# Three-layer gated mixing, Fourier and retention network forward pass with feed-forward blocks

A Trainium2 kernel in raw Bass, and a series of changes to it. Each change is traced through the code, then its result is given.

The sync engine streams blocks of 2048 columns into three `raw` slots in the sequence of `ORDER`, weight chunks ("w") and modulation blocks ("a") mixed. The scalar engine copies each weight chunk into `w_hi`, the vector engine subtracts to get `w_lo` or runs `ada` on a modulation block, and one `raw_done` increment for each entry frees its slot. The tensor engine multiplies the high and low parts in three passes into the two `pair` accumulators, sends transposes and small products through the two `tp` buffers as numbered jobs, and collects modulation columns in `adap`. The gpsimd engine computes reciprocal square roots with `ALU.pow` and loads side inputs. Every engine keeps its own program order, and counting semaphores such as `hi_done`, `raw_done`, `w_used`, `tp_done`, `lo_done` and `ada_used` order the engines against each other.

## The inputs

The reference program's inputs, by name, type and shape:

~~~text
x: float32 [1, 256, 1024]
p: float32 [1, 1, 256, 256]
norm_mix_pre: float32 [1, 1024]
w_in: float32 [1, 1024, 8192]
lb_gamma_fwd: float32 [1, 1024]
lb_gamma_bwd: float32 [1, 1024]
hg_norm: float32 [1, 1024]
sg_w: float32 [1, 8, 128, 128]
sg_b: float32 [1, 8, 128]
sg_ln_g: float32 [1, 512]
sg_ln_b: float32 [1, 512]
w_a: float32 [1, 1024, 1024]
w_b: float32 [1, 512, 1024]
w_out: float32 [1, 1024, 1024]
norm_mix_post: float32 [1, 1024]
norm_ffn_pre: float32 [1, 1024]
w_gate: float32 [1, 1024, 2816]
w_up: float32 [1, 1024, 2816]
w_down: float32 [1, 2816, 1024]
norm_ffn_post: float32 [1, 1024]
w_ple: float32 [1, 256, 1024]
w_ple_gate: float32 [1, 1024, 1024]
c_2: float32 [1, 1024]
w_ada_2: float32 [2, 1024, 6144]
b_ada_2: float32 [2, 6144]
norm_mix_g_2: float32 [2, 1024]
norm_ffn_g_2: float32 [2, 1024]
w_fourier_out_2: float32 [1, 1024, 1024]
w_ret_in_2: float32 [1, 1024, 6144]
w_ret_out_2: float32 [1, 2048, 1024]
w_ffn_in_2: float32 [2, 1024, 5632]
w_ffn_out_2: float32 [2, 2816, 1024]
final_norm_g_2: float32 [1024]
w_ada_final_2: float32 [1024, 2048]
b_ada_final_2: float32 [2048]
~~~

## The kernel

This version passes the check below. Parts that the changes do not touch are left out, as marked.

~~~python
from contextlib import ExitStack
import concourse.bass as bass
from concourse import mybir
F32 = mybir.dt.float32
F32R = mybir.dt.float32r
U8 = mybir.dt.uint8
ALU = mybir.AluOpType
ACT = mybir.ActivationFunctionType
AX = mybir.AxisListType
P = 128
S = 256
TT = S // P
D = 1024
KT = D // P
FF = 2816
FT = FF // P
HEADS = 8
HH = HEADS // 2
RH = 4
RV = 512
EPS = 1e-6
TINY = 1.1754943508222875e-38
WARM = 30
RAW = 3
WS = 4
GROUPS = FT // 2
STAGES = [("zu", 2), ("zv", 2), ("qa", 2), ("fa", 2), ("ba", 2), ("zi", 4), ("zg", 4),
          ("qb", 2), ("fb", 2), ("bb", 2), ("ga", 4), ("gb", 4), ("wb", 2), ("wa", 4),
          ("wout", 4), ("ffn0", 2 * GROUPS), ("down0", GROUPS), ("ple", 1), ("pleg", 4),
          ("fo", 4), ("ffn1", 2 * GROUPS), ("down1", GROUPS), ("rva", 4), ("rq", 4), ("rk", 4), ("rvb", 4),
          ("rg", 8), ("ro", 8), ("ffn2", 2 * GROUPS), ("down2", GROUPS)]
W0 = {}
NW = 0
for _name, _n in STAGES:
    W0[_name] = NW
    NW += _n
WIDE = 2
PEELED = 3
NADA = 56
def ffn_adas(name):
    return [W0[name] + 2 * j - 1 for j in range(PEELED, GROUPS)]
ADA_TICKS = [3, 4, 5, 6, 7, 18]
ADA_TICKS += ffn_adas("ffn0") + [W0["down0"] + j for j in range(6)]
ADA_TICKS += ffn_adas("ffn1") + [W0["down1"] + j for j in range(4)]
ADA_TICKS += [W0["rva"] + 2, W0["rva"] + 3, W0["rq"], W0["rq"] + 2, W0["rk"]]
ADA_TICKS += [W0["rvb"] + j for j in range(4)] + [W0["rg"] + 7, W0["ro"], W0["ro"] + 1]
ADA_TICKS += ffn_adas("ffn2") + [W0["down2"] + j for j in range(4)]
assert len(ADA_TICKS) == NADA
ADA_AT = {w: a for a, w in enumerate(ADA_TICKS)}
ADA_STATIC = {w: a for w, a in ADA_AT.items() if not any(w in ffn_adas(f) for f in ("ffn0", "ffn1", "ffn2"))}
def stream_order():
    order = [("w", w) for w in range(WS)]
    for w in range(NW):
        if w + WS < NW:
            order.append(("w", w + WS))
        if w in ADA_AT:
            order.append(("a", ADA_AT[w]))
    return order
ORDER = stream_order()
AT_RAW = {c: n for n, c in enumerate(ORDER)}
NRAW = len(ORDER)
COLS = {}
NCOL = 0
for _name, _n in [("mix_pre", 8), ("ffn_pre", 8), ("mix_g", 16), ("ffn_g", 16), ("fin_g", 8),
                  ("c", 8), ("gamma", 16), ("sg_b", 8), ("b_ada", 112)]:
    COLS[_name] = NCOL
    NCOL += _n
def plan_psum():
    use, u = {}, 0
    for name, n in [("zu", 1), ("zv", 1), ("qa", 1), ("fa", 1), ("ba", 1), ("zi", 2), ("zg", 2),
                    ("qb", 1), ("fb", 1), ("bb", 1), ("ga", 2), ("gb", 2), ("wb", 2), ("wa", 2),
                    ("wout", 2), ("ffn0", GROUPS), ("down0", 2), ("ple", 2), ("pleg", 2),
                    ("fo", 2), ("ffn1", GROUPS), ("down1", 2), ("rva", 2), ("rq", 2), ("rk", 2), ("rvb", 2),
                    ("rg", 4), ("ro", 2), ("ffn2", GROUPS), ("down2", 2)]:
        use[name] = u
        u += n
    jobs, release, split, counts, splits, k = {}, [], {}, {}, 0, 0
    table = [("norm0", 4, "norm"), ("sgu", 2, "sgu_read"), ("pa", 16, "p_copied"),
             ("offa", 2, "off_copied"), ("pva", 2, "pv_read"), ("tb", 2, "split"), ("pb", 16, "p_copied"),
             ("offb", 2, "off_copied"), ("pvb", 2, "pv_read"), ("ta", 4, "split"),
             ("tm", 4, "split"), ("norm1", 4, "norm"),
             ("h0", WIDE, "split"), ("rows0", 2, "row_copied"), ("tx", 4, "split"),
             ("norm2", 2, "norm"), ("dft1", 4, "split"), ("norm2b", 2, "norm"), ("dft1b", 4, "split"), ("dft2", 4, "split"),
             ("norm3", 4, "norm"), ("h1", WIDE, "split"), ("rows1", 2, "row_copied"),
             ("norm4", 4, "norm"), ("sc", 4, "sc_read"), ("rows2", 2, "row_copied"),
             ("av", 8, "av_read"), ("ty", 8, "split"), ("norm5", 4, "norm"),
             ("h2", WIDE, "split"), ("rows3", 2, "row_copied"), ("norm6", 4, "fin_read")]
    for name, n, kind in table:
# ... lines 89 to 101 left out
USE, JOB, RELEASE, SPLIT = plan_psum()
def tile_job(name, t):
    return JOB["norm2b"] if name == "norm2" and t else JOB[name] + 2 * t
RQ = {}
NRQ = 0
# ... lines 107 to 110 left out
SS = {q: n + 1 for n, q in enumerate(RQ[name] + t for name, k in [
    ("norm0", 2), ("mix", 4), ("ffn", 2), ("norm2", 2), ("norm3", 2), ("norm4", 2), ("norm5", 2), ("norm6", 2)]
    for t in range(k))}
def program(nc, stream, x, pT, cols, rows, sg_wT, masks, ident, dft, rot, decay, outT):
    with ExitStack() as ctx:
        base = (nc.sbuf_base + 255) // 256 * 256
        def sb(name, kb, shape, dt=F32):
            return nc.alloc_sbuf_tensor_at(name, shape, dt, offset=int(base + kb * 1024))
# ... lines 119 to 182 left out
        pair = [ctx.enter_context(nc.psum_tensor(f"pair{i}", [P, 2, 512], F32)) for i in range(2)]
        tp = [ctx.enter_context(nc.psum_tensor(f"tp{i}", [P, 512], F32)) for i in range(2)]
        adap = ctx.enter_context(nc.psum_tensor("adap", [P, 512], F32))
        sems = {}
        def sem(name):
            if name not in sems:
                sems[name] = ctx.enter_context(nc.semaphore(name))
            return sems[name]
# ... lines 191 to 244 left out
        y_done = sem("y_done")
        def colv(name, i, n=1):
            return col[:, COLS[name] + i:COLS[name] + i + n]
        def at_least(eng, s, value, per=0, i=None):
# ... lines 249 to 254 left out
        def wait_evac(eng, use, passes=None):
            at_least(eng, evac[use % 2], use // 2 + 1, 1, passes)
        block = ctx.enter_context(nc.Block())
        @block.sync
        def _(sp):
# ... lines 260 to 263 left out
            for n in range(RAW):
                sp.dma_start(raw[:, n, :], stream[n]).then_inc(landed[n], 16)
            turns = NRAW // RAW
            with sp.Fori(1, turns) as i:
                for n in range(RAW):
                    sp.wait_ge(raw_done, i * RAW + (n + 1 - RAW))
                    sp.dma_start(raw[:, n, :], stream[i * RAW + n]).then_inc(landed[n], 16)
            for n in range(turns * RAW, NRAW):
                sp.wait_ge(raw_done, n + 1 - RAW)
                sp.dma_start(raw[:, n % RAW, :], stream[n]).then_inc(landed[n % RAW], 16)
            for j in range(4):
                t, half = j // 2, j % 2
# ... lines 276 to 280 left out
        def _(pool):
            g = nc.gpsimd
            g.memset(ones[:], 1.0)
            g.memset(expo[:], -0.5).then_inc(consts, 1)
            pool.dma_start(sgw[:], sg_wT).then_inc(sgu_in, 16)
            pool.dma_start(lnrow[:, 0, :], rows[0:1, 0:512].to_broadcast([P, 512])).then_inc(sgu_in, 16)
            pool.dma_start(lnrow[:, 1, :], rows[0:1, 512:1024].to_broadcast([P, 512])).then_inc(sgu_in, 16)
            pool.dma_start(hgrow[:].rearrange("p a b -> p (a b)"), rows[1:2, :].to_broadcast([P, D])).then_inc(hg_in, 16)
            pool.dma_start(mskf[:], masks).then_inc(hg_in, 16)
            pool.wait_ge(consts, 1)
            def rsqrt(q, n=1, w=1):
                for r in range(q, q + n):
                    pool.wait_ge(ms_done, r + 1)
                    g.tensor_tensor(st[:, r, 2, 0:w], st[:, r, 1, 0:w], expo[:, 0:w], ALU.pow).then_inc(rstd_done, 1)
            def key_updates(half):
                for lv in range(1, 8):
                    h = 1 << (lv - 1)
                    v = [a[:].rearrange("p a (b two h) -> p (a b) two h", two=2, h=h) for a in (kf, kb, tf, tb)]
                    nb = HH * S // (2 * h)
                    pool.wait_ge(hg_staged, 8 * half + lv + 1)
                    if lv == 1:
                        pool.wait_ge(hg_qupd, 8 * half + 1)
                    else:
                        pool.wait_ge(hg_tot, 6 * half + lv - 1)
                    g.tensor_tensor(v[0][:, :, 0, :], v[0][:, :, 0, :], v[2][:, :, 1, 0:1].to_broadcast([P, nb, h]), ALU.mult)
                    g.tensor_tensor(v[1][:, :, 1, :], v[1][:, :, 1, :], v[3][:, :, 0, 0:1].to_broadcast([P, nb, h]), ALU.mult).then_inc(hg_kupd, 1)
            rsqrt(RQ["norm0"], 2)
            rsqrt(RQ["ln"], 2)
            key_updates(0)
            for half in range(2):
                wait_evac(pool, USE["zg"] + half)
                if half == 0:
                    pool.wait_ge(hg_in, 32)
                z = zg[:, :, half * 512:(half + 1) * 512]
                g.tensor_tensor(z, z, hgrow[:, half:half + 1, :].to_broadcast([P, TT, 512]), ALU.mult).then_inc(zg_done, 1)
            rsqrt(RQ["pva"], 2, 4)
            key_updates(1)
            rsqrt(RQ["pvb"], 2, 4)
            pool.wait_ge(tp_done, JOB["ta"] + 4)
            pool.dma_start(prow[:].rearrange("p a b -> p (a b)"),
                           rows[2:4, :].rearrange("(o a) b -> o (a b)", o=1).to_broadcast([P, 2 * D])).then_inc(prow_in, 16)
            for t in range(TT):
                pool.wait_ge(tp_done, JOB["tm"] + 2 * t + 2)
                pool.dma_start(xres[:, t, :], x[:, t, :]).then_inc(x_again[t], 16)
            pool.wait_ge(merged, 2)
            pool.dma_start(praw[:], pT).then_inc(p_in, 16)
            rsqrt(RQ["mix"], 4)
            rsqrt(RQ["ffn"], 2)
            pool.wait_ge(w_used, W0["down0"] + GROUPS)
            pool.dma_start(csr[:], dft).then_inc(dft_in, 16)
            rsqrt(RQ["norm2"], 2)
            rsqrt(RQ["norm3"], 2)
            pool.wait_ge(tp_done, JOB["rows1"] + 2)
            pool.dma_start(dt[:], decay).then_inc(decay_in, 16)
            pool.dma_start(rt[:], rot).then_inc(rot_in, 16)
            rsqrt(RQ["norm4"], 2)
            rsqrt(RQ["av"], 8)
            rsqrt(RQ["norm5"], 2)
            rsqrt(RQ["norm6"], 2)
        @block.tensor
        def _(pe):
            def passes(a, b):
                return [(a[1], b[0]), (a[0], b[0]), (a[0], b[1])]
            wsp = (w_hi, w_lo)
            def wait_chunk(w, i=None):
                at_least(pe, raw_done, AT_RAW["w", w] + 1, 6, i)
            def claim_pair(use, i=None):
                if use >= 2:
                    wait_evac(pe, use - 2, i)
            def claim(k):
                if k >= 2:
                    name, value = RELEASE[k - 2]
                    pe.wait_ge(sem(name), value)
# ... lines 354 to 367 left out
            def wide(w, use, i=None):
                for c in range(2):
                    wide_chunk(w + c, use, c, i)
# ... lines 371 to 417 left out
            def tiles(a):
                return lambda part, k, t: a[part][:, k, t * P:(t + 1) * P]
            def turn(k, srcs):
# ... lines 421 to 423 left out
                mm.then_inc(tp_done, 1)
            def ada(a, i=None):
                at_least(pe, raw_done, AT_RAW["a", a] + 1, 6, i)
                for half in range(2):
                    n = 2 * a + half
                    dst = adap[:, n:n + 1] if i is None else adap[:, bass.ds(i * 4 + n, 1)]
                    for b in range(2):
                        mm = pe.matmul(dst, acc[:, a % 2, b, half * P:(half + 1) * P], ones[:, 0:1],
                                       start=(b == 0), stop=(b == 1))
                mm.then_inc(ada_used, 1)
            def ada_after(w):
                if w - 2 in ADA_STATIC:
                    ada(ADA_STATIC[w - 2])
# ... lines 437 to 443 left out
            def wait_split(name, n):
                pe.wait_ge(lo_done, SPLIT[JOB[name]] + n)
# ... lines 446 to 452 left out
            def ffn(name, jobs, norm, split):
                w, use, k, a = W0[name], USE[name], JOB[jobs], ADA_AT[ffn_adas(name)[0]]
                def hidden(j):
                    wait_evac(pe, use + j)
                    turn(k + j, [prod[:, j % 2, t, m * P:(m + 1) * P] for m in range(2) for t in range(TT)])
                turned_head(w, use, norm, split)
                hidden(0)
                for c in range(2):
                    feat(w + 4 + c, use + 2, c)
                hidden(1)
                with pe.Fori(0, (GROUPS - PEELED) // 2) as i:
                    for v in range(2):
                        j = PEELED + v
                        for c in range(2):
                            feat(w + 2 * j + c, use + j, c, i)
                        ada(a + v, i)
# ... lines 469 to 489 left out
            def across(half):
# ... lines 491 to 493 left out
                for s in range(2):
# ... lines 495 to 500 left out
                    mm.then_inc(tp_done, 1)
            def values(half):
                pe.wait_ge(sem("p_copied"), 16 * half + 16)
                pe.wait_ge(sem("off_copied"), 2 * half + 2)
                for t in range(TT):
                    k = JOB["pva" if half == 0 else "pvb"] + t
                    claim(k)
                    for hd in range(HH):
                        for s in range(2):
                            mm = pe.matmul(tp[k % 2][:, hd * P:(hd + 1) * P], at[:, s, hd, t * P:(t + 1) * P],
                                           vv[:, s, (HH * half + hd) * P:(HH * half + hd + 1) * P],
                                           start=(s == 0), stop=(s == 1))
                    mm.then_inc(tp_done, 1)
# ... lines 514 to 621 left out
            def turn_head(hd):
                pe.wait_ge(y_done, hd + 1)
                for t in range(TT):
                    turn(JOB["ty"] + 2 * hd + t, [gg[:, t, (4 * hd + k) * P:(4 * hd + k + 1) * P] for k in range(4)])
            for c in range(8):
                wide_chunk(W0["rg"] + c, USE["rg"] + c // 2, c % 2)
                ada_after(W0["rg"] + c)
                if c == 0:
                    wait_evac(pe, USE["rvb"])
                    wait_evac(pe, USE["rvb"] + 1)
                    pe.wait_ge(sem("sc_read"), RH)
                if c < RH:
# ... lines 634 to 651 left out
        def _(act):
            sc = nc.scalar
            def split_hi(w, i=None):
# ... lines 655 to 658 left out
                if w >= WS:
                    at_least(act, w_used, w - WS + 1, 4, i)
                sc.activation(w_hi[:, w % WS, :], raw[:, n % RAW, :], ACT.Copy).then_inc(hi_done, 1)
            def tick(w, i=None):
                split_hi(w + WS, i)
            def pair_ready(w, i=None):
                at_least(act, w_used, w + 1, 4, i)
            def evacuate(dst, use, func, scale=1.0, last=True):
                ins = sc.activation(dst, pair[use % 2][:], func, scale=scale)
                if last:
                    ins.then_inc(evac[use % 2], 1)
            def hi(k, dst, src=None, i=None):
                if src is None:
                    at_least(act, tp_done, k + 1, 2, i)
                    src = tp[k % 2][:]
                sc.activation(dst, src, ACT.Copy).then_inc(t_hi, 1)
            def norm_squares(q, t, n_x):
                act.wait_ge(x_ready, n_x) if n_x else act.wait_ge(x_in[t], 16)
                sc.activation(xn[:, t, :], xres[:, t, :], ACT.Square, accum_out=st[:, q, 0, 0:1]).then_inc(ss_done, 1)
# ... lines 678 to 691 left out
            def turned(k, dst, q, t):
                hi(k, dst[0][:, 4 * q:4 * q + 4, t * P:(t + 1) * P], _four(tp[k % 2][:], k))
            def turned_tile(name, dst, t):
                for q in range(2):
                    turned(JOB[name] + 2 * t + q, dst, q, t)
            def _four(a, k):
                act.wait_ge(tp_done, k + 1)
                return a.rearrange("p (k s) -> p k s", k=4)
# ... lines 700 to 730 left out
            def ffn(name, jobs):
                w, use, k, n0 = W0[name], USE[name], JOB[jobs], (GROUPS - WIDE) * int(name[-1])
                def gate(j, i=None):
                    pair_ready(w + 2 * j + 1, i)
                    if j == WIDE:
                        act.wait_ge(tp_done, k + 1)
                    elif j > WIDE:
                        at_least(act, hid_done, n0 + j - WIDE, 2, i)
                    sc.activation(prod[:, j % 2, :, :], pair[(use + j) % 2][:, :, 0:256], ACT.Silu).then_inc(silu_done, 1)
                def hidden_hi(j, i=None):
                    wait_evac(act, use + j, i)
                    dst = gt[0][:, 2 * j:2 * j + 2, :] if i is None else gt[0][:, bass.ds(i * 4 + 2 * j, 2), :]
                    sc.activation(dst, prod[:, j % 2, :, :], ACT.Copy).then_inc(hid_hi, 1)
                for j in range(WIDE):
                    gate(j)
                    if j:
                        hi(k, gt[0][:, 0:2, :], _two(tp[k % 2][:], k))
                    tick(w + 2 * j)
                    tick(w + 2 * j + 1)
                for j in range(WIDE, PEELED):
                    gate(j)
                    hidden_hi(j)
                    hi(k + 1, gt[0][:, 2:4, :], _two(tp[(k + 1) % 2][:], k + 1))
                    tick(w + 2 * j)
                    tick(w + 2 * j + 1)
                with act.Fori(0, (GROUPS - PEELED) // 2) as i:
                    for j in range(PEELED, PEELED + 2):
                        gate(j, i)
                        hidden_hi(j, i)
                        tick(w + 2 * j, i)
                        tick(w + 2 * j + 1, i)
            def _two(a, k):
                act.wait_ge(tp_done, k + 1)
                return a.rearrange("p (a b) -> p a b", a=2)
# ... lines 765 to 772 left out
            for w in range(WS):
                split_hi(w)
            sc.activation(ca[:], colv("c", 0, 8), ACT.Silu).then_inc(ca_done, 1)
            norm_his("norm0", 1)
            act.wait_ge(lb_e, 1)
# ... lines 778 to 812 left out
            def boundary(w, q, name, n_x):
                norm_squares(q, 0, n_x)
                tick(w - 3)
                norm_his(name, 0)
                tick(w - 2)
                tick(w - 1)
                norm_squares(q + 1, 1, n_x + 1)
                tick(w)
                norm_his(name, 1)
# ... lines 822 to 873 left out
            for t in range(TT):
# ... lines 875 to 881 left out
                if t:
                    tick(W0["ple"])
                turned_tile("tx", ht, t)
            act.wait_ge(dft_in, 16)
            act.wait_ge(w_used, W0["ple"] + 1)
# ... lines 887 to 889 left out
            def dft_his(name, t, groups):
                for gr in groups:
                    hi(JOB[name] + gr, tt[0][:, t, gr, :])
            for t in range(TT):
                if t == 0:
                    act.wait_ge(half_ready, 6)
                else:
                    pair_ready(w)
                sc.activation(gsig[:, t, :].rearrange("p (a b) -> p a b", a=2), pair[(USE["pleg"] + t) % 2][:],
                              ACT.Sigmoid).then_inc(evac[(USE["pleg"] + t) % 2], 1)
                if t:
                    dft_his("dft1", 0, (0, 1))
                norm_squares(RQ["norm2"] + t, t, 5 + t)
                if t:
                    dft_his("dft1", 0, (2, 3))
                norm_his("norm2", t)
                if t == 0:
                    tick(w - 3)
            dft_his("dft1b", 1, range(4))
            for c in (w - 2, w - 1, w):
                tick(c)
            for gr in range(4):
                k = JOB["dft2"] + gr
                act.wait_ge(tp_done, k + 1)
                hi(k, ht[0][:, 2 * gr:2 * gr + 2, :], tp[k % 2][:].rearrange("p (a b) -> p a b", a=2))
            boundary(W0["fo"] + 3, RQ["norm3"], "norm3", 7)
            ffn("ffn1", "h1")
            for w in range(W0["down1"], W0["down1"] + GROUPS - 4):
                if w == W0["down1"] + 4:
                    gate_rows("rows1", grow[1])
                tick(w)
            boundary(W0["down1"] + GROUPS - 1, RQ["norm4"], "norm4", 9)
            def values(name, gr):
                c = gr % 2
                tick(W0[name] + 2 * c)
                pair_ready(W0[name] + 2 * c + 1)
                evacuate(vr[:, :, gr * RV:(gr + 1) * RV], USE[name] + c, ACT.Copy)
                tick(W0[name] + 2 * c + 1)
            values("rva", 0)
            values("rva", 1)
            for w in range(W0["rq"], W0["rvb"]):
                tick(w)
            values("rvb", 2)
            values("rvb", 3)
            def head_his(hd):
                for t in range(TT):
                    turned(JOB["ty"] + 2 * hd + t, gt, hd, t)
            gate_rows("rows2", grow[0])
            for gr in range(4):
# ... lines 939 to 947 left out
                tick(W0["rg"] + 2 * gr + 1)
            tick(W0["ro"])
            head_his(3)
            for w in range(W0["ro"] + 1, W0["ro"] + 4):
                tick(w)
            boundary(W0["ro"] + 7, RQ["norm5"], "norm5", 11)
            ffn("ffn2", "h2")
            for w in range(W0["down2"], W0["down2"] + GROUPS - 1):
                if w == W0["down2"] + 3:
                    gate_rows("rows3", grow[1])
                tick(w)
            for t in range(TT):
                norm_squares(RQ["norm6"] + t, t, 13 + t)
        @block.vector
        def _(dve):
            v = nc.vector
            steps = [0]
            def link(ins):
                steps[0] += 1
                ins.then_inc(step, 1)
                dve.wait_ge(step, steps[0])
            def as_f32(a):
                return a.bitcast(F32)
            whi32 = as_f32(w_hi[:])
            ht32, gt32, tt32 = as_f32(ht[0][:]), as_f32(gt[0][:]), as_f32(tt[0][:])
            def split_lo(w, i=None):
                if w >= NW:
                    return
                n = AT_RAW["w", w]
                at_least(dve, hi_done, w + 1, 4, i)
                v.tensor_tensor(w_lo[:, w % WS, :], raw[:, n % RAW, :], whi32[:, w % WS, :],
                                ALU.subtract).then_inc(raw_done, 1)
            def ada(a, i=None):
                n = AT_RAW["a", a]
                at_least(dve, landed[n % RAW], 16 * (n // RAW + 1), 32, i)
                if a >= 2:
                    at_least(dve, ada_used, a - 1, 2, i)
                for k in range(KT):
                    src, dst = raw[:, n % RAW, k * 256:(k + 1) * 256], acc[:, a % 2, k % 2, :]
                    if k < 2:
                        ins = v.tensor_scalar(dst, src, ca[:, k:k + 1], None, ALU.mult)
                    else:
                        at_least(dve, ada_step, 7 * a + k - 1, 14, i)
                        ins = v.scalar_tensor_tensor(out=dst, in0=src, scalar=ca[:, k:k + 1], in1=dst,
                                                     op0=ALU.mult, op1=ALU.add)
                    ins.then_inc(raw_done if k == KT - 1 else ada_step, 1)
            def tick(w, i=None):
                split_lo(w + WS, i)
                if w in ADA_STATIC:
                    ada(ADA_STATIC[w])
            def ready(use, t, w, halves):
                if t == 0:
# ... lines 1000 to 1002 left out
            def mean_square(q):
                dve.wait_ge(ss_done, SS[q])
                v.tensor_scalar(st[:, q, 1, 0:1], st[:, q, 0, 0:1], 1.0 / D, EPS, ALU.mult, ALU.add).then_inc(ms_done, 1)
                dve.wait_ge(rstd_done, q + 1)
            def two(a):
                return a.rearrange("p (a b) -> p a b", a=2)
# ... lines 1009 to 1025 left out
            def norm_jobs(name, t, scale, shift=None):
                scaled(name, t, scale, shift, lambda k, half: hb[:, k % 2, :])
                for half in range(2):
                    k = tile_job(name, t) + half
                    dve.wait_ge(norm_read, RELEASE[k][1])
                    dve.wait_ge(t_hi, SPLIT[k] + 1)
                    where = (slice(None), slice(4 * half, 4 * half + 4), slice(t * P, (t + 1) * P))
                    v.tensor_tensor(ht[1][where], hb[:, k % 2, :].rearrange("p (k s) -> p k s", k=4), ht32[where],
                                    ALU.subtract).then_inc(lo_done, 1)
            def lo(k, dst, hi32, src, i=None):
                at_least(dve, t_hi, SPLIT[k] + 1, 2, i)
                v.tensor_tensor(dst, src, hi32, ALU.subtract).then_inc(lo_done, 1)
            def turned(k, dst, hi32, q, t):
                where = (slice(None), slice(4 * q, 4 * q + 4), slice(t * P, (t + 1) * P))
                lo(k, dst[1][where], hi32[where], tp[k % 2][:].rearrange("p (k s) -> p k s", k=4))
            def turned_tile(name, dst, hi32, t):
                for q in range(2):
                    turned(JOB[name] + 2 * t + q, dst, hi32, q, t)
            def post(q, t, use, row):
                mean_square(q)
                p = (use + t) % 2
                v.scalar_tensor_tensor(out=two(xn[:, t, :]), in0=pair[p][:], scalar=st[:, q, 2, 0:1], in1=two(row),
                                       op0=ALU.mult, op1=ALU.mult).then_inc(evac[p], 1)
                wait_evac(dve, use + t)
                v.tensor_tensor(xres[:, t, :], xres[:, t, :], xn[:, t, :], ALU.add).then_inc(x_ready, 1)
            def gated_post(t, use, w, halves, row, rows):
# ... lines 1052 to 1056 left out
                v.tensor_tensor(xres[:, t, :], xres[:, t, :], xn[:, t, :], ALU.add).then_inc(x_ready, 1)
            def mod_columns(a, b, used):
                dve.wait_ge(ada_used, used)
                link(v.tensor_tensor(mod[:, a:b], adap[:, a:b], colv("b_ada", a, b - a), ALU.add))
            def mod_scale(n, at_col, gain):
                link(v.scalar_tensor_tensor(out=moda[:, n, :], in0=mod[:, at_col:at_col + 8], scalar=1.0, in1=gain,
                                            op0=ALU.add, op1=ALU.mult))
            def gate_diagonals(at_col, read=None, dg=dg):
                if read is not None:
                    dve.wait_ge(tp_done, read)
                for m in range(KT):
                    ins = v.tensor_scalar(dg[:, m, :], idn[:], mod[:, at_col + m:at_col + m + 1], None, ALU.mult)
                ins.then_inc(dg_done, 1)
            def ffn(name, jobs):
                w, use, k, n0 = W0[name], USE[name], JOB[jobs], int(name[-1])
                def gate(j, i=None):
                    at_least(dve, silu_done, GROUPS * n0 + j + 1, 2, i)
                    v.tensor_tensor(prod[:, j % 2, :, :], prod[:, j % 2, :, :], pair[(use + j) % 2][:, :, 256:512],
                                    ALU.mult).then_inc(evac[(use + j) % 2], 1)
                def hidden_lo(j, i=None):
                    where = slice(2 * j, 2 * j + 2) if i is None else bass.ds(i * 4 + 2 * j, 2)
                    at_least(dve, hid_hi, (GROUPS - WIDE) * n0 + j - WIDE + 1, 2, i)
                    v.tensor_tensor(gt[1][:, where, :], prod[:, j % 2, :, :], gt32[:, where, :],
                                    ALU.subtract).then_inc(hid_done, 1)
                def turned_lo(j):
                    lo(k + j, gt[1][:, 2 * j:2 * j + 2, :], gt32[:, 2 * j:2 * j + 2, :],
                       tp[(k + j) % 2][:].rearrange("p (a b) -> p a b", a=2))
                for j in range(WIDE):
                    gate(j)
                    if j:
                        turned_lo(0)
                    tick(w + 2 * j)
                    tick(w + 2 * j + 1)
                for j in range(WIDE, PEELED):
                    gate(j)
                    tick(w + 2 * j)
                    hidden_lo(j)
                    turned_lo(1)
                    tick(w + 2 * j + 1)
                with dve.Fori(0, (GROUPS - PEELED) // 2) as i:
                    for j in range(PEELED, PEELED + 2):
                        ada(ADA_AT[w + 2 * j - 1], i)
                        gate(j, i)
                        tick(w + 2 * j, i)
                        hidden_lo(j, i)
                        tick(w + 2 * j + 1, i)
# ... lines 1103 to 1175 left out
            gamma = colv("gamma", 0, 16)
            v.tensor_tensor(lbt[:, 0, :], gamma, gamma, ALU.subtract).then_inc(lb_e, 1)
            dve.wait_ge(lb_e, 2)
            link(v.reciprocal(lbt[:, 2, :], lbt[:, 1, :]))
# ... lines 1180 to 1198 left out
            def gate_positions():
                for t in range(TT):
                    k = JOB["sgu"] + t
                    dve.wait_ge(tp_done, k + 1)
                    v.tensor_tensor(vg[:, t, :].rearrange("p (a b) -> p a b", a=8), tp[k % 2][:].rearrange("p (a b) -> p a b", a=8),
                                    colv("sg_b", 0, 8).unsqueeze(2).to_broadcast([P, 8, 64]), ALU.add).then_inc(sem("sgu_read"), 1)
                    dve.wait_ge(sem("sgu_read"), t + 1)
                    v.tensor_tensor(u[:, t, :], u[:, t, :], vg[:, t, :], ALU.mult).then_inc(b_out, 1)
# ... lines 1207 to 1245 left out
            merge(0)
            turned_tile("tm", ht, ht32, 0)
            tick(W0["wa"])
            tick(W0["wa"] + 1)
            merge(1)
            turned_tile("tm", ht, ht32, 1)
            tick(W0["wa"] + 2)
            tick(W0["wa"] + 3)
            dve.wait_ge(prow_in, 16)
            w = W0["wout"]
            for t in range(TT):
                dve.wait_ge(x_again[t], 16)
                post(RQ["mix"] + 2 * t, t, USE["wout"], prow[:, 0, :])
                norm(RQ["mix"] + 2 * t + 1, t, w + 2 if t else None)
                if t:
                    tick(w + 3)
                norm_jobs("norm1", t, colv("ffn_pre", 0, 8))
                if t == 0:
                    tick(w)
                    tick(w + 1)
            ffn("ffn0", "h0")
            mod_columns(0, 24, 14)
            mod_scale(0, 8, colv("mix_g", 0, 8))
            gate_diagonals(16)
            w = W0["down0"]
            for c in range(GROUPS - 4):
                tick(w + c)
                if c == 0:
                    dve.wait_ge(pt_hi, 1)
                    v.tensor_tensor(pt[1][:], praw[:], as_f32(pt[0][:]), ALU.subtract).then_inc(pt_done, 1)
            post(RQ["ffn"], 0, USE["down0"], prow[:, 1, :])
            tick(w + GROUPS - 4)
            tick(w + GROUPS - 3)
            post(RQ["ffn"] + 1, 1, USE["down0"], prow[:, 1, :])
            turned_tile("tx", ht, ht32, 0)
            tick(w + GROUPS - 2)
            tick(w + GROUPS - 1)
            tick(W0["ple"])
            turned_tile("tx", ht, ht32, 1)
            dve.wait_ge(cs_hi, 1)
            v.tensor_tensor(cs[1][:], csr[:], as_f32(cs[0][:]), ALU.subtract).then_inc(cs_done, 1)
            w = W0["pleg"] + 3
            def dft_los(name, t, groups):
                for gr in groups:
                    k = JOB[name] + gr
                    lo(k, tt[1][:, t, gr, :], tt32[:, t, gr, :], tp[k % 2][:])
# ... lines 1292 to 1296 left out
                v.tensor_tensor(xres[:, t, :], xres[:, t, :], xn[:, t, :], ALU.add).then_inc(x_ready, 1)
                if t:
                    dft_los("dft1", 0, (1,))
                norm(RQ["norm2"] + t, t)
                if t:
                    dft_los("dft1", 0, (2, 3))
                norm_jobs("norm2", t, moda[:, 0, :], mod[:, 0:8])
                if t == 0:
                    tick(w - 3)
            dft_los("dft1b", 1, range(4))
            for c in (w - 2, w - 1, w):
                tick(c)
            for gr in range(4):
                k = JOB["dft2"] + gr
                lo(k, ht[1][:, 2 * gr:2 * gr + 2, :], ht32[:, 2 * gr:2 * gr + 2, :], tp[k % 2][:].rearrange("p (a b) -> p a b", a=2))
            mod_columns(24, 40, 20)
            mod_scale(1, 32, colv("ffn_g", 0, 8))
            def boundary(w, use, halves, row, rows, q, name, scale, shift):
                gated_post(0, use, w, halves, row, rows)
                norm(q, 0)
                norm_jobs(name, 0, scale, shift)
                tick(w - 3)
                tick(w - 2)
                gated_post(1, use, w, halves, row, rows)
                norm(q + 1, 1, w - 1)
                tick(w)
                norm_jobs(name, 1, scale, shift)
            boundary(W0["fo"] + 3, USE["fo"], 7, grow[0][:], 2, RQ["norm3"], "norm3", moda[:, 1, :], mod[:, 24:32])
            ffn("ffn1", "h1")
            mod_columns(40, 48, 28)
            gate_diagonals(40, JOB["rows0"] + 2)
            for w in range(W0["down1"], W0["down1"] + GROUPS - 4):
                tick(w)
            mod_columns(48, 64, 32)
            mod_scale(2, 56, colv("mix_g", 8, 8))
            boundary(W0["down1"] + GROUPS - 1, USE["down1"], 8, grow[1][:], 4, RQ["norm4"], "norm4", moda[:, 2, :], mod[:, 48:56])
            for c in range(4):
                tick(W0["rva"] + c)
            dve.wait_ge(rot_in, 16)
            for n, name in enumerate(("rq", "rk")):
                dst = qr if n == 0 else kr
                for m in range(2):
                    tick(W0[name] + 2 * m)
                    use = USE[name] + m
                    dve.wait_ge(w_used, W0[name] + 2 * m + 2)
                    src = pair[use % 2][:].rearrange("p a (x s) -> p (a x) s", x=2)
                    if n or m:
                        dve.wait_ge(rot_done, 2 * n + m)
                    v.tensor_tensor(rab[:, 0, :, :], src, rt[:, 0:1, :].to_broadcast([P, 4, S]), ALU.mult)
                    v.tensor_tensor(rab[:, 1, :, :], src, rt[:, 1:2, :].to_broadcast([P, 4, S]), ALU.mult).then_inc(evac[use % 2], 1)
                    wait_evac(dve, use)
                    c, d = [rab[:, y, :, :].rearrange("p (a x) s -> p a x s", x=2) for y in range(2)]
                    v.tensor_tensor(dst[:, 2 * m:2 * m + 2, 0, :], c[:, :, 0, :], d[:, :, 1, :], ALU.subtract)
                    v.tensor_tensor(dst[:, 2 * m:2 * m + 2, 1, :], d[:, :, 0, :], c[:, :, 1, :], ALU.add).then_inc(rot_done, 1)
                    tick(W0[name] + 2 * m + 1)
            mod_columns(64, 72, 37)
            gate_diagonals(64, None, dgb)
            dve.wait_ge(decay_in, 16)
            for c in range(4):
                tick(W0["rvb"] + c)
                for hd in ((), (0,), (1, 2), (3,))[c]:
                    k = JOB["sc"] + hd
                    dve.wait_ge(tp_done, k + 1)
                    v.tensor_tensor(ar[:, hd, :, :], tp[k % 2][:].rearrange("p (a b) -> p a b", a=2), dt[:, hd, :, :],
                                    ALU.mult).then_inc(sem("sc_read"), 1)
            def gated_head(hd):
                dve.wait_ge(sem("av_read"), 2 * hd + 2)
                wait_evac(dve, USE["rg"] + hd)
                for t in range(TT):
                    z = gg[:, t, hd * RV:(hd + 1) * RV]
                    ins = v.tensor_tensor(z, z, yr[t][:, hd * RV:(hd + 1) * RV], ALU.mult)
                ins.then_inc(y_done, 1)
            def head_los(hd):
                for t in range(TT):
                    turned(JOB["ty"] + 2 * hd + t, gt, gt32, hd, t)
            dve.wait_ge(sem("sc_read"), RH)
            for c in range(8):
                tick(W0["rg"] + c)
                if c < RH:
                    for t in range(TT):
                        k, q = JOB["av"] + 2 * c + t, RQ["av"] + 2 * c + t
                        dve.wait_ge(tp_done, k + 1)
                        link(v.bn_stats(bn[:, t, :], tp[k % 2][:]))
                        link(v.bn_aggr(mv[:, t, :], bn[:, t, :]))
                        v.tensor_scalar(st[:, q, 1, 0:1], mv[:, t, 1:2], EPS, None, ALU.add).then_inc(ms_done, 1)
                    for t in range(TT):
                        k, q = JOB["av"] + 2 * c + t, RQ["av"] + 2 * c + t
                        dve.wait_ge(rstd_done, q + 1)
                        v.tensor_scalar(yr[t][:, c * RV:(c + 1) * RV], tp[k % 2][:], mv[:, t, 0:1], st[:, q, 2, 0:1],
                                        ALU.subtract, ALU.mult).then_inc(sem("av_read"), 1)
                if c == 4:
                    gated_head(0)
                    gated_head(1)
                if c == 5:
                    head_los(0)
                if c == 6:
                    head_los(1)
                    gated_head(2)
                    gated_head(3)
                    head_los(2)
            tick(W0["ro"])
            head_los(3)
            for w in range(W0["ro"] + 1, W0["ro"] + 4):
                tick(w)
            mod_columns(72, 88, 44)
            mod_scale(3, 80, colv("ffn_g", 8, 8))
            boundary(W0["ro"] + 7, USE["ro"], 9, grow[0][:], 6, RQ["norm5"], "norm5", moda[:, 3, :], mod[:, 72:80])
            ffn("ffn2", "h2")
            mod_columns(88, 96, 52)
            gate_diagonals(88)
            for w in range(W0["down2"], W0["down2"] + GROUPS - 1):
                tick(w)
            mod_columns(96, 112, NADA)
            mod_scale(4, 104, colv("fin_g", 0, 8))
            for t in range(TT):
                gated_post(t, USE["down2"], W0["down2"] + GROUPS - 1, 10, grow[1][:], 8)
                norm(RQ["norm6"] + t, t)
                scaled("norm6", t, moda[:, 4, :], mod[:, 96:104], lambda k, half: outb[:, k - JOB["norm6"], :])
def kernel(**inputs):
    import numpy as np
    import concourse.bacc as bacc
    from concourse.bass_utils import run_bass_kernel_spmd
    def get(name):
        return np.ascontiguousarray(inputs[name])
    def deep(w, n):
        k, cols = w.shape
        kt = 2048 // n
        a = w.reshape(k // (kt * P), kt, P, cols // n, n)
        return a.transpose(3, 0, 2, 1, 4).reshape(-1, P, 2048)
# ... lines 1426 to 1431 left out
    def outer(w):
        return w.reshape(-1, 2, P, D).transpose(0, 2, 1, 3).reshape(-1, P, 2048)
# ... lines 1434 to 1436 left out
    for name, n in (("q", 1024), ("f", 1024), ("b", 1024), ("zi", 1024), ("zg", 1024), ("zu", 512), ("zv", 512),
                    ("ga", 1024), ("gb", 1024)):
        z[name] = w_in[:, off:off + n]
        off += n
    ri, fi, fo = get("w_ret_in_2")[0], get("w_ffn_in_2"), get("w_ffn_out_2")
    parts = {
        "zu": deep(z["zu"], 512), "zv": deep(z["zv"], 512),
        "zi": deep(z["zi"], 512), "zg": deep(z["zg"], 512), "ga": deep(z["ga"], 512), "gb": deep(z["gb"], 512),
        "wa": outer(get("w_a")[0]), "wb": outer(get("w_b")[0]), "wout": outer(get("w_out")[0]),
        "ffn0": gate_up(get("w_gate")[0], get("w_up")[0]), "down0": outer(get("w_down")[0]),
        "ple": outer(get("w_ple")[0]), "pleg": outer(get("w_ple_gate")[0]), "fo": outer(get("w_fourier_out_2")[0]),
        "ffn1": gate_up(fi[0][:, :FF], fi[0][:, FF:]), "down1": outer(fo[0]),
        "rq": deep(ri[:, 0:1024], 256), "rk": deep(ri[:, 1024:2048], 256),
# ... lines 1450 to 1459 left out
    def columns(a):
        return a.reshape(-1, P).T
# ... lines 1462 to 1495 left out
    for name, a in arrays.items():
        arrays[name] = a = np.ascontiguousarray(a)
        args.append(nc.dram_tensor(name, a.shape, mybir.dt.from_np(a.dtype), kind="ExternalInput").ap())
    args.append(nc.dram_tensor("outT", (KT, P, S), F32, kind="ExternalOutput").ap())
# ... lines 1500 to 1503 left out
~~~

## The check

Each version is built for the chip and then run in the instruction-level simulator with its race detector on. The run must end, and the outputs must be finite and agree with the reference within bounds. A version can fail by a data race (a PSUM bank conflict among them), a semaphore race, a deadlock, NaN or inf, wrong values, a read of memory that it has not written, or a refusal by the build. The simulator fills memory that was never written with NaN and refuses most reads of bytes that still belong to an earlier tile.

## Change 1, to the kernel above

This one passes the check and is taken as given; a later change starts from it.

~~~diff
--- before.py
+++ after.py
@@ -48,6 +48,8 @@
 assert len(ADA_TICKS) == NADA
 ADA_AT = {w: a for a, w in enumerate(ADA_TICKS)}
 ADA_STATIC = {w: a for w, a in ADA_AT.items() if not any(w in ffn_adas(f) for f in ("ffn0", "ffn1", "ffn2"))}
+NORMED = {"norm1": W0["wout"] + 3, "norm3": W0["fo"] + 3, "norm4": W0["down1"] + GROUPS - 1, "norm5": W0["ro"] + 7}
+POOL_LO = [w + 1 + j for w in NORMED.values() for j in range(2)]
 def stream_order():
     order = [("w", w) for w in range(WS)]
     for w in range(NW):
@@ -304,6 +306,17 @@
                         pool.wait_ge(hg_tot, 6 * half + lv - 1)
                     g.tensor_tensor(v[0][:, :, 0, :], v[0][:, :, 0, :], v[2][:, :, 1, 0:1].to_broadcast([P, nb, h]), ALU.mult)
                     g.tensor_tensor(v[1][:, :, 1, :], v[1][:, :, 1, :], v[3][:, :, 0, 0:1].to_broadcast([P, nb, h]), ALU.mult).then_inc(hg_kupd, 1)
+            def split_los(w):
+                for c in (w + 1, w + 2):
+                    n = AT_RAW["w", c]
+                    pool.wait_ge(hi_done, c + 1)
+                    pool.wait_ge(raw_done, n)
+                    g.tensor_tensor(w_lo[:, c % WS, :], raw[:, n % RAW, :], w_hi[:, c % WS, :].bitcast(F32),
+                                    ALU.subtract).then_inc(raw_done, 1)
+            def norm_rsqrts(name):
+                rsqrt(RQ[name])
+                split_los(NORMED[name])
+                rsqrt(RQ[name] + 1)
             rsqrt(RQ["norm0"], 2)
             rsqrt(RQ["ln"], 2)
             key_updates(0)
~~~

## Change 2, to the kernel above

~~~diff
--- before.py
+++ after.py
@@ -1402,9 +1402,10 @@
             mod_scale(3, 80, colv("ffn_g", 8, 8))
             boundary(W0["ro"] + 7, USE["ro"], 9, grow[0][:], 6, RQ["norm5"], "norm5", moda[:, 3, :], mod[:, 72:80])
             ffn("ffn2", "h2")
-            mod_columns(88, 96, 52)
+            tick(W0["down2"])
+            mod_columns(88, 96, 48)
             gate_diagonals(88)
-            for w in range(W0["down2"], W0["down2"] + GROUPS - 1):
+            for w in range(W0["down2"] + 1, W0["down2"] + GROUPS - 1):
                 tick(w)
             mod_columns(96, 112, NADA)
             mod_scale(4, 104, colv("fin_g", 0, 8))
~~~

The change runs the first down2 tick before mod_columns(88, 96) and gate_diagonals(88), and lowers the awaited ada_used count from 52 to 48. Two things are to be checked: whether adap columns 88 to 95 are final and safe to read once ada_used is 48, and whether tick(W0["down2"]) can finish before dg_done is raised for rows3.

`ada(a)` writes adap columns 2a and 2a + 1, so columns 88 to 95 come from ada(44) to ada(47) and are final at `ada_used` 48. The bank is another matter. `W0["down2"]` is 171, and its tick runs ada(52) before the read. The last step of ada(52) raises `raw_done` to 176 chunks plus 53 modulation blocks, 229. That is exactly what tensor's ada(52) awaits before writing columns 104 and 105. Vector's adap read comes after the raise, so that wait does not hold the matmuls back until the read is over.

`tick(W0["down2"])` itself awaits `hi_done` 176 and `ada_used` 51. Scalar raises the former in the first trip of its down2 loop, and reaches `gate_rows("rows3", grow[1])` only at `W0["down2"] + 3`. Neither queue asks for `dg_done` on this way.

The values read are final, but `adap` is a single 2 KiB bank. The Trainium skill ("PSUM — Partial Sum Buffer") makes a vector read beside a tensor write in one bank and quadrant a collision, disjoint columns included. Read and write are unordered.

Verdict: it fails with a data race.

Result: the version failed with a data race.

~~~text
PsumBankConflict: PSUM bank conflict (core 0): PE WRITE(adap) and the earlier DVE READ(adap) both use PSUM bank 6, partitions 0-31, and nothing orders them: the earlier instruction is DVE instruction #1139 and engine PE is only synchronized with DVE instructions through #1138. Two engines may not access one 2048-byte PSUM bank within the same 32-partition quadrant at the same time, reads included and whether or not their bytes overlap (here partitions 0-127 on DVE and 0-127 on PE): the bank is one single-ported RAM per partition and the hardware does not arbitrate. On trn2 the NEFF runs to completion and NRT reports TRAINIUM_NC_ERROR_TYPE_PSUM_COLLISION (NRT_EXEC_COMPLETED_WITH_ERR, code 1004), a colliding read can return corrupted data and a colliding Activation or DVE write is mostly dropped; measured for every pairing of a PE write, an Activation read or write and a DVE read or write in one block, clean across quadrants and across banks. Order the two with a semaphore wait, or put them on different banks. (neuron-cc's scheduler fences such pairs, in a pass concourse does not run; Tile serializes the accesses to each PSUM bank.)
[cut]
~~~

## Change 3, to the kernel above

~~~diff
--- before.py
+++ after.py
@@ -1323,10 +1323,11 @@
                 norm_jobs(name, 1, scale, shift)
             boundary(W0["fo"] + 3, USE["fo"], 7, grow[0][:], 2, RQ["norm3"], "norm3", moda[:, 1, :], mod[:, 24:32])
             ffn("ffn1", "h1")
-            mod_columns(40, 48, 28)
-            gate_diagonals(40, JOB["rows0"] + 2)
             for w in range(W0["down1"], W0["down1"] + GROUPS - 4):
                 tick(w)
+                if w == W0["down1"]:
+                    mod_columns(40, 48, 24)
+                    gate_diagonals(40, JOB["rows0"] + 2)
             mod_columns(48, 64, 32)
             mod_scale(2, 56, colv("mix_g", 8, 8))
             boundary(W0["down1"] + GROUPS - 1, USE["down1"], 8, grow[1][:], 4, RQ["norm4"], "norm4", moda[:, 2, :], mod[:, 48:56])
~~~

The change moves mod_columns(40, 48) and gate_diagonals(40) to after the first down1 tick, and lowers the awaited ada_used count from 28 to 24. Two things are to be checked: whether the first down1 tick can complete without the dg_done increment that now follows it, and whether adap columns 40 to 47 are final and safe to read once ada_used is 24.

`tick(W0["down1"])`, with `W0["down1"]` 106, awaits `hi_done` 111 for chunk 110, then `landed` and `ada_used` 27 for ada(28). Scalar issues the copy of chunk 110 in the first trip of its own down1 loop and calls `gate_rows("rows1", grow[1])` only at `W0["down1"] + 4`. Neither queue asks for `dg_done` on the way to that tick.

Columns 40 to 47 are written by ada(20) to ada(23), two columns each, so they are final at `ada_used` 24. The split of chunk 110 also sits behind `w_used` 107, the use of chunk 106, which places ada(27) of ffn1 before the read. ada(28) is not placed. Its vector half, now ahead of the read, raises `raw_done` to 111 chunks plus 29 modulation blocks, 140, and tensor's ada(28) awaits just that before it writes columns 56 and 57.

So that write and vector's read of columns 40 to 47 are unordered in the single bank of `adap`. The Trainium skill ("PSUM — Partial Sum Buffer") states that such a pair collides even at different addresses.

Verdict: it fails with a data race.

Result: the version failed with a data race.

~~~text
PsumBankConflict: PSUM bank conflict (core 0): PE WRITE(adap) and the earlier DVE READ(adap) both use PSUM bank 6, partitions 0-31, and nothing orders them: the earlier instruction is DVE instruction #714 and engine PE is only synchronized with DVE instructions through #713. Two engines may not access one 2048-byte PSUM bank within the same 32-partition quadrant at the same time, reads included and whether or not their bytes overlap (here partitions 0-127 on DVE and 0-127 on PE): the bank is one single-ported RAM per partition and the hardware does not arbitrate. On trn2 the NEFF runs to completion and NRT reports TRAINIUM_NC_ERROR_TYPE_PSUM_COLLISION (NRT_EXEC_COMPLETED_WITH_ERR, code 1004), a colliding read can return corrupted data and a colliding Activation or DVE write is mostly dropped; measured for every pairing of a PE write, an Activation read or write and a DVE read or write in one block, clean across quadrants and across banks. Order the two with a semaphore wait, or put them on different banks. (neuron-cc's scheduler fences such pairs, in a pass concourse does not run; Tile serializes the accesses to each PSUM bank.)
[cut]
~~~

## Change 4, to the kernel above

~~~diff
--- before.py
+++ after.py
@@ -1369,6 +1369,8 @@
             def head_los(hd):
                 for t in range(TT):
                     turned(JOB["ty"] + 2 * hd + t, gt, gt32, hd, t)
+            mod_columns(64, 72, 36)
+            gate_diagonals(64, None, dgb)
             dve.wait_ge(sem("sc_read"), RH)
             for c in range(8):
                 tick(W0["rg"] + c)
@@ -1402,9 +1404,10 @@
             mod_scale(3, 80, colv("ffn_g", 8, 8))
             boundary(W0["ro"] + 7, USE["ro"], 9, grow[0][:], 6, RQ["norm5"], "norm5", moda[:, 3, :], mod[:, 72:80])
             ffn("ffn2", "h2")
-            mod_columns(88, 96, 52)
+            tick(W0["down2"])
+            mod_columns(88, 96, 48)
             gate_diagonals(88)
-            for w in range(W0["down2"], W0["down2"] + GROUPS - 1):
+            for w in range(W0["down2"] + 1, W0["down2"] + GROUPS - 1):
                 tick(w)
             mod_columns(96, 112, NADA)
             mod_scale(4, 104, colv("fin_g", 0, 8))
~~~

The change adds mod_columns(64, 72, 36) and gate_diagonals(64, None, dgb) before the rg loop, and runs the first down2 tick before mod_columns(88, 96), which now awaits 48. Two things are to be checked: whether adap columns 88 to 95 are final once ada_used is 48, and whether dgb is written only while unread, with dg_done matching the counts its waiters expect.

`ada(a)` writes columns 2a and 2a + 1, so columns 88 to 95 are final at `ada_used` 48. The tick ahead of that read also lets tensor's ada(52) write columns 104 and 105 of the same bank unordered. That fault lies behind ffn2, much later in vector's queue.

`gate_diagonals(64, None, dgb)` after the rk loop remains, so dgb is now filled twice and `dg_done` gains an increment. In the table two rows2 jobs, fed by dgb, follow four sc jobs; `claim` frees their buffers at `sc_read` 3 and 4, which vector raises before the new lines. Vector's highest `tp_done` wait there is `JOB["sc"] + 4`. The rows2 jobs raise the next two counts, and `read` is None, so vector overwrites dgb beside tensor's read.

The second pass computes the same products, from columns that are final at 36; the race detector refuses the unordered write whatever its values. The new adap read also lacks an order against ada(39), but tensor issues that after the matmuls of chunk 133, so dgb is met first.

Verdict: it fails with a data race.

Result: the version failed with a data race.

~~~text
RaceCondition: Single-core race (core 0)
WRITE(dgb_100) without proper synchronization with prior op READ(dgb_100) which is PE instruction #5231, but this WRITE is only synchronized with PE instructions through #5230.
Prior Instruction I-4829 :  PE Matmult wait:S[sc_read]>=3 out=[dt.float32@tp0_set:[[512, 128], [1, 512]]] in=[dt.float32@dgb_100_set:[[1024, 128], [1, 512]], dt.float32@ones_59_set:[[128, 128], [1, 128]]] start_tensor_calc=True stop_tensor_calc=True tile_size=(128, 128) tile_position=(0, 0)  update:S[tp_done]++1
[cut]
~~~

## Change 5, on top of change 1

~~~diff
--- before.py
+++ after.py
@@ -919,12 +919,11 @@
                 if t == 0:
                     tick(w - 3)
             dft_his("dft1b", 1, range(4))
-            for c in (w - 2, w - 1, w):
-                tick(c)
             for gr in range(4):
                 k = JOB["dft2"] + gr
-                act.wait_ge(tp_done, k + 1)
-                hi(k, ht[0][:, 2 * gr:2 * gr + 2, :], tp[k % 2][:].rearrange("p (a b) -> p a b", a=2))
+                hi(k, ht[0][:, 2 * gr:2 * gr + 2, :], _two(tp[k % 2][:], k))
+                if gr != 2:
+                    tick(w - 2 + (gr + 1) // 2)
             boundary(W0["fo"] + 3, RQ["norm3"], "norm3", 7)
             ffn("ffn1", "h1")
             for w in range(W0["down1"], W0["down1"] + GROUPS - 4):
@@ -983,6 +982,9 @@
                 return a.bitcast(F32)
             whi32 = as_f32(w_hi[:])
             ht32, gt32, tt32 = as_f32(ht[0][:]), as_f32(gt[0][:]), as_f32(tt[0][:])
+            def after_pool(n):
+                if ORDER[n - 1] in [("w", w) for w in POOL_LO]:
+                    dve.wait_ge(raw_done, n)
             def split_lo(w, i=None):
                 if w >= NW:
                     return
~~~

The change interleaves three scalar-engine ticks with the dft2 hi copies, takes their tp_done wait from _two, and defines after_pool in the vector block. Two things are to be checked: whether hi_done reaches the counts that vector's three ticks await before vector releases any dft2 tp buffer, and whether _two orders each hi copy after the tp_done of its own job.

`tick(77)`, `tick(78)` and `tick(79)` on vector still stand ahead of its dft2 loop and await `hi_done` 82, 83 and 84. Scalar now raises these after its hi copies of dft2 jobs 0, 1 and 3. Counts 82 and 83 come, and vector parks in `split_lo(83)` on 84.

Scalar goes on to job 2 and parks on `tp_done` `JOB["dft2"] + 3`. Tensor must `claim` the tp buffer of job 2, which job 0 used; dft2 is of kind "split", so the claim awaits the `lo_done` of job 0. Jobs of the kinds "norm" and "split" each raise `lo_done` once, and 12 and 24 of them stand before dft2, so that count is 37. Only vector's `lo` for job 0 raises it, and this `lo` follows `split_lo(83)`. Vector waits for scalar, scalar for tensor, tensor for vector: the circle is closed.

`_two(tp[k % 2][:], k)` is evaluated as an argument, so its `act.wait_ge(tp_done, k + 1)` is issued before the copy; `hi` gets a `src` and adds no wait. Each copy follows its own job. `after_pool` is only defined. The second place holds, and the run cannot end.

Verdict: it deadlocks.

Result: the version deadlocked.

~~~text
DeadlockException: Deadlock detected!
simulate(): machine quiescent with 51 timeline(s) still parked — deadlock:
  core 0 I-291: parked on SemWait { wait: SyncWait { sync_type: semaphore, id: 116, ant_name: Some("ms_done"), wait_mode: sem_ge_imm, wait_value: Some(17), wait_reg: None }, receive_overhead_ns: 35 }
  core 0 I-293: parked on DeviceAcquire { device: Engine { engine: Pool, component: WAIT_STAGE }, role: OTHER, parts: DeviceParts { mask: 65535, mode: 0 } }
  core 0 I-295: parked on DeviceAcquire { device: Engine { engine: Pool, component: WAIT_STAGE }, role: OTHER, parts: DeviceParts { mask: 65535, mode: 0 } }
  core 0 I-3192: parked on DeviceAcquire { device: Engine { engine: PE, component: WAIT_STAGE }, role: OTHER, parts: DeviceParts { mask: 65535, mode: 0 } }
[cut]
~~~
